# A change to a kernel

A Trainium2 kernel in raw Bass. Each change is traced through the code before it is run; then its result is given, and at the end why.

## The inputs

From the reference program:

~~~python
D_MODEL = 1024
BATCH = 1
SEQ = 1024
DEPTH = 1
DEC_BATCH = 1
DEC_SEQ = 64
PAST_LEN = 512
CHUNK = 64
D_A = 512
D_B = 512
CONV_A = 31
CONV_B = 3
D_FF = 2816
CONV_F = 3
D_IN = 2 * D_A + 3 * D_B + 2 * D_MODEL
RMS_EPS = 1e-6
LN_EPS = 1e-5
kernel_name = "gated_parallel_conv_streaming_encoder"
_drawn_inputs = setup_inputs
def setup_inputs(seed: int = 0) -> dict:
    key = jax.random.key(seed)
    ks = jax.random.split(key, 24)
    f32 = jnp.float32
    nrm = lambda k, shape, s: jax.random.normal(k, shape, f32) * s
    return {
        "x_prompt": nrm(ks[0], (BATCH, SEQ, D_MODEL), 1.0),
        "x_sample": nrm(ks[1], (DEC_BATCH, DEC_SEQ, D_MODEL), 1.0),
        "cache_conv_a": nrm(ks[2], (DEPTH, DEC_BATCH, CONV_A - 1, D_A), 0.5),
        "cache_conv_b": nrm(ks[3], (DEPTH, DEC_BATCH, CONV_B - 1, D_B), 0.5),
        "cache_ffn_conv": nrm(ks[4], (DEPTH, DEC_BATCH, CONV_F - 1, D_FF), 0.5),
        "norm1_g": 1.0 + nrm(ks[5], (DEPTH, D_MODEL), 0.02),
        "w_in": nrm(ks[6], (DEPTH, D_MODEL, D_IN), D_MODEL ** -0.5),
        "b_gate": nrm(ks[7], (DEPTH, 2 * D_MODEL), 0.02),
        "dw_a": nrm(ks[8], (DEPTH, CONV_A, D_A), CONV_A ** -0.5),
        "b_dw_a": nrm(ks[9], (DEPTH, D_A), 0.02),
        "ln_a_g": 1.0 + nrm(ks[10], (DEPTH, D_A), 0.02),
        "ln_a_b": nrm(ks[11], (DEPTH, D_A), 0.02),
        "w_a_out": nrm(ks[12], (DEPTH, D_A, D_MODEL), D_A ** -0.5),
        "dw_b": nrm(ks[13], (DEPTH, CONV_B, D_B), CONV_B ** -0.5),
        "w_b_out": nrm(ks[14], (DEPTH, D_B, D_MODEL), D_B ** -0.5),
        "w_o": nrm(ks[15], (DEPTH, D_MODEL, D_MODEL), D_MODEL ** -0.5),
        "norm2_g": 1.0 + nrm(ks[16], (DEPTH, D_MODEL), 0.02),
        "w_up": nrm(ks[17], (DEPTH, D_MODEL, 2 * D_FF), D_MODEL ** -0.5),
        "dw_f": nrm(ks[18], (DEPTH, CONV_F, D_FF), CONV_F ** -0.5),
        "w_down": nrm(ks[19], (DEPTH, D_FF, D_MODEL), D_FF ** -0.5),
        "final_g": 1.0 + nrm(ks[20], (D_MODEL,), 0.02),
    }
def setup_inputs(seed=0):
    import zlib
    import numpy as np
    out = dict(_drawn_inputs(seed))
    spreads = {}
    factors = {'b_gate': 8.0,
     'b_dw_a': 4.783,
     'ln_a_g': 7.39,
     'ln_a_b': 8.0,
     'norm2_g': 2.858,
     'final_g': 8.677,
     'cache_conv_b': 3.299}
    for name, (base, spread) in spreads.items():
        noise = np.random.default_rng([zlib.crc32(name.encode()), seed]).standard_normal(out[name].shape)
        drawn = base * np.exp(spread * noise) if base else spread * noise
        out[name] = __import__('jax').numpy.asarray(drawn.astype(out[name].dtype))
    for name, factor in factors.items():
        out[name] = (out[name] * factor).astype(out[name].dtype)
    return out
~~~

## The kernel

This version passes the check below. Parts that the changes do not touch are left out, as marked.

~~~python
from contextlib import ExitStack
import concourse.bass as bass
from concourse import mybir
F32 = mybir.dt.float32
F32R = mybir.dt.float32r
ALU = mybir.AluOpType
ACT = mybir.ActivationFunctionType
P = 128
CHUNKS = 3
def streaming_encoder(nc: bass.Bass, ins, outs):
    D = ins["x_prompt"].shape[2]
    NP = ins["x_prompt"].shape[1]
    NS = ins["x_sample"].shape[1]
    TAPS_A, DA = ins["dw_a"].shape[1:]
    TAPS_B, DB = ins["dw_b"].shape[1:]
    TAPS_F, DF = ins["dw_f"].shape[1:]
    RMS_EPS, LN_EPS = 1e-6, 1e-5
    KD, KA, KB, KF = D // P, DA // P, DB // P, DF // P
    HA, H = TAPS_A - 1, TAPS_B - 1
    assert TAPS_F == TAPS_B == 3 and KA == KB == 4 and KD == 8 and KF % 2 == 0
    P0 = 2 * H
    S0 = P0 + NP
    W = S0 + NS
    CW = W // CHUNKS
    assert CW * CHUNKS == W and CW % 2 == 0 and CW <= 512
    UW = 2 * HA + NP + NS
    CVW = UW - HA
    US = 2 * HA + NP
    CS = HA + NP
    TILES = [(0, r, P, P0 + r) for r in range(0, NP, P)] + [(1, 0, NS, S0)]
    NT = len(TILES)
    SW = NT * P
    T3 = NT // CHUNKS
    CUTS = [P0] + [P0 + T3 * P * c for c in range(1, CHUNKS)] + [W]
# ... lines 35 to 40 left out
    N_WO = N_P2 + 2 * KD
    N_F = N_WO + KD
    G = KF // 2
    X_A, Y_A = 0, NT // 2
    X_B, Y_B = X_A + KA, Y_A + KA
    X_P1, Y_P1 = X_B + 3 * KB // 2, Y_B + 3 * KB // 2
    X_P2, Y_P2 = X_P1 + KD, Y_P1 + KD
# ... lines 48 to 54 stand in the diff
    S_LNR = S_VAR + 1
    S_XT = S_LNR + 2
    S_STATE = S_XT + NT
    S_MS = S_STATE + 1
# ... lines 59 to 64 stand in the diff
        [("dw_a", TAPS_A * KA), ("b_dw_a", KA)],
        [("cache_conv_a", HA * KA), ("cache_conv_b", H * KB)],
# ... lines 67 to 71 left out
        pack_rows.append(sum(r for _, r in pack))
        assert pack_rows[-1] <= P and n % 2 == 0
        for name, rows in pack:
# ... lines 75 to 79 left out
    def place(name, shape, dtype, offset=None):
        size = 4
        for s in shape[1:]:
            size *= s
        if offset is None:
            offset = at[0]
            at[0] += -(-size // 64) * 64
            assert at[0] <= nc.sbuf_usable_end
# ... lines 88 to 120 stand in the diff
    EB = EA + CVW
    EC = EB + SW
# ... lines 123 to 126 left out
    stream = res[:, :].rearrange("p (c n) -> p c n", c=KD)
    x_slot = [xr[:, s * D:(s + 1) * D] for s in range(3)]
# ... lines 129 to 135 stand in the diff
    ST_B = 2 * HA * KA
    ST_F = ST_B + 2 * H * KB
    def every(ap, first, count, step, k):
        return ap[:, first:first + count * step].rearrange("p (r c) -> p r c", c=step)[:, :, bass.ds(k, 1)]
# ... lines 140 to 148 stand in the diff
        x_in = [sem(f"x_in{s}") for s in range(3)]
        xr_in = [sem(f"xr_in{s}") for s in range(2)]
        params_in, g1_in, gf_in = sem("params_in"), sem("g1_in"), sem("gf_in")
        w_in = [sem("w_in0"), sem("w_in1")]
        wd_in = sem("wd_in")
        stored = sem("stored")
# ... lines 155 to 161 stand in the diff
        warm = sem("warm")
        ss_done, sq_done, silu_done, state_done = sem("ss_done"), sem("sq_done"), sem("silu_done"), sem("state_done")
        xhat_done, hist_done, u_part, tap_done = sem("xhat_done"), sem("hist_done"), sem("u_part"), sem("tap_done")
        b_step, ln_step, prod_done, stat_step = sem("b_step"), sem("ln_step"), sem("prod_done"), sem("stat_step")
        f_step, y_done = sem("f_step"), sem("y_done")
        wo_part, added_part = sem("wo_part"), sem("added_part")
        value_part, ac_part, qhi_part, qlo_part = sem("value_part"), sem("ac_part"), sem("qhi_part"), sem("qlo_part")
        last_added = sem("last_added")
        def last_wo(c):
            return (wo_part, c + 1) if c < CHUNKS - 1 else (unit_done, N_F)
        def last_wo_added(c):
            return (added_part, c + 1) if c < CHUNKS - 1 else (y_out, Y_F0)
        LAST_BANKS = 4
        TURN_BEFORE = [(1, 1), (1, 3), (1, 7), (2, 1), (2, 4), (2, 6)]
        NORM_AFTER = [(1, 4), (1, 6), (2, 2), (2, 4)]
        def rows3(ap):
            return ap.rearrange("p (c n) -> p c n", c=CHUNKS)
        def bank(b):
            return b[:, :, 0:CW]
# ... lines 181 to 186 left out
        def output_banks(t):
            b, first_bank = OUT_BANKS[t]
            return b[0:TILES[t][2], first_bank:first_bank + 2, :].rearrange("p b n -> p (b n)")
# ... lines 190 to 193 left out
        w_up_cols = ins["w_up"].rearrange("l (k p) c -> p (l k) c", p=P)
# ... lines 195 to 203 left out
        def _(sp):
# ... lines 205 to 210 left out
            def load(src, c, n0, per=0, i=0, first=False):
                s, k = n0 % 2, src.shape[1]
                if not first:
                    n = n0 + per * i
                    sp.wait_ge(wlo_done, n - 1)
                sp.dma_start(w_raw[:, s, 0:k * P].rearrange("p (k c) -> p k c", k=k),
                             src[:, :, bass.ds(c, P)]).then_inc(w_in[s], 16)
# ... lines 218 to 226 left out
            for k, pack in enumerate(PACKS):
                r = 0
                for name, rows in pack:
                    src = ins[name]
                    dims = " ".join("abcd"[:len(src.shape) - 1])
                    src = src.rearrange(f"{dims} (k p) -> ({dims} k) p", p=P)
# ... lines 233 to 242 left out
            for n0, gate, proj in ((N_P1, GB, w_b_cols), (N_P2, GA, w_a_cols)):
                with sp.Fori(1, KD // 2 + 1) as i:
                    load(w_in_cols, gate - 2 * P + 2 * P * i, n0 - 4, 4, i)
                    load(w_in_cols, gate - P + 2 * P * i, n0 - 3, 4, i)
                    load(proj, 2 * P * i - 2 * P, n0 - 2, 4, i)
                    load(proj, 2 * P * i - P, n0 - 1, 4, i)
# ... lines 249 to 263 stand in the diff
            for s, group in enumerate(("p", "s")):
                sp.dma_start(outs[f"new_conv_a_{group}"].rearrange("l b r (c p) -> (l b r c) p", p=P),
# ... lines 266 to 277 left out
        def _(pool):
# ... lines 279 to 302 left out
            pool.wait_ge(qlo_done, KB + 2 * KA)
            pool.memset(stream[:, :, 0:P0], 0.0).then_inc(pads_done, 1)
            pool.wait_ge(s_full, S_XT + NT - SKIP)
# ... lines 306 to 311 stand in the diff
                                   ALU.mult, ALU.add).then_inc(mean_done, 1)
# ... lines 313 to 316 left out
        def _(pe):
            def products(dst, w_at, a, cols, k, first, last):
                hi, lo = a
# ... lines 320 to 330 stand in the diff
                start = cols[0] - (c * CW if cuts is None else cuts[c])
# ... lines 332 to 348 stand in the diff
                    if c < len(hooks) and hooks[c]:
                        hooks[c]()
            def turn_params():
                pe.wait_ge(params_in, 16 * sum(len(p) for p in PACKS))
                pe.wait_ge(s_out, S_COLS)
                for k, rows in enumerate(pack_rows):
                    last = pe.transpose(S[:, 0, pack_at[k]:pack_at[k] + rows], packs[0:rows, k, :],
                                        ident[0:rows, 0:rows])
                last.then_inc(s_full, 1)
            def turn_input(t):
                rows = TILES[t][2]
                pe.wait_ge(xhat_done, t + 1)
                b, first_bank, free = (Y, 1, y_out) if t % 2 else (S, 0, s_out)
                if t >= 2:
                    pe.wait_ge(free, t // 2)
                for k in range(KD):
                    last = pe.transpose(b[:, first_bank + k // 4, (k % 4) * P:(k % 4) * P + rows],
# ... lines 366 to 376 left out
                def before(k):
                    if k == 0:
                        turned(need[c])
                    for t in turns.get((n, c, k), ()):
                        turn_input(t)
# ... lines 382 to 480 left out
            def ffn_in(c):
                return lambda k: pe.wait_ge(hlo_done, KD + KD * c + k + 1)
            def rms_columns():
# ... lines 484 to 486 left out
            def rms_row(part):
                def run():
                    if part == 0:
                        pe.wait_ge(stat_step, KD + 2)
# ... lines 491 to 520 stand in the diff
            pe.wait_ge(f_step, F_STEPS * (KF - 1) + 1)
            pe.wait_ge(s_out, S_FST)
            pe.transpose(S[0:2 * H * KF, 0, 0:P], state[:, ST_F:], ident[:, :]).then_inc(s_full, 1)
            def turn_output(t):
                _, _, rows, c0 = TILES[t]
# ... lines 526 to 531 left out
                for k in range(KD):
# ... lines 533 to 535 left out
                    pe.wait_ge(last_added, added)
# ... lines 537 to 544 stand in the diff
                    if (c, m) in TURN_BEFORE:
                        turn_output(TURN_BEFORE.index((c, m)))
                    j = c * KD + m
                    if j >= LAST_BANKS:
                        pe.wait_ge(last_added, j - LAST_BANKS + 1)
                    elif j < CHUNKS:
# ... lines 551 to 557 stand in the diff
        @block.scalar
        def _(act):
            act.wait_ge(const_done, 3)
            act.activation(state_rows[:, 0, 0:NT], half, ACT.Square).then_inc(warm, 1)
# ... lines 562 to 725 left out
            act.activation(state_rows[0:HA * KA, 0:2, :].rearrange("p a n -> p (a n)"), S[0:HA * KA, 0, 0:2 * P],
                           ACT.Copy).then_inc(state_done, 1)
# ... lines 728 to 789 stand in the diff
                if t >= XHAT:
# ... lines 791 to 794 left out
            def input_lo(t):
                _, _, rows, c0 = TILES[t]
# ... lines 797 to 872 left out
                def conv(a, b, done):
                    out = v_row[:, a:b]
                    dve.tensor_scalar(out, bw_in[:, a - H:b - H], col("dw_b", c), None, ALU.mult).then_inc(b_step, 1)
                    for k in range(1, TAPS_B):
                        dve.wait_ge(b_step, done + k)
                        dve.scalar_tensor_tensor(out, bw_in[:, a - H + k:b - H + k], col("dw_b", k * KB + c), out,
                                                 ALU.mult, ALU.add).then_inc(b_step, 1)
# ... lines 880 to 988 left out
            def add_residual(i, u):
                bk, out = ((X, x_out), (Y, y_out))[u]
# ... lines 991 to 998 left out
            with dve.Fori(0, KD // 2 - 1) as i:
                for u in range(2):
                    split_lo(N_WO + 2 + u, 2, i)
# ... lines 1002 to 1008 stand in the diff
                part = slice(c * CW, (c + 1) * CW)
                dve.wait_ge(*last_wo(c))
                dve.tensor_tensor(stream[:, KD - 1, part], Y[:, c, 0:CW], stream[:, KD - 1, part],
                                  ALU.add).then_inc(last_wo_added(c)[0], 1)
                for k in range(KD):
# ... lines 1014 to 1033 stand in the diff
                    dve.scalar_tensor_tensor(out, src, col("dw_f", k * KF + f), out,
                                             ALU.mult, ALU.add).then_inc(f_step, 1)
            def conv(f, k):
                if k:
                    dve.wait_ge(f_step, F_STEPS * f + 1 + k)
                conv_tap(f, k, P0, W)
# ... lines 1040 to 1046 stand in the diff
                    conv_tap(f, small, S0, S0 + H)
# ... lines 1048 to 1113 stand in the diff
            dve.wait_ge(f_step, F_STEPS * KF)
            for c in range(CHUNKS):
                part = slice(CUTS[c], CUTS[c + 1])
# ... lines 1117 to 1123 stand in the diff
                dve.scalar_tensor_tensor(out_rows[0:rows, t, :], output_banks(t), rs[0:rows, t:t + 1],
                                         gf_row[0:rows, :], ALU.mult, ALU.mult).then_inc(y_done, 1)
            dve.wait_ge(gf_in, 16)
            for c in range(CHUNKS):
# ... lines 1128 to 1134 stand in the diff
                    if (c, m) in NORM_AFTER:
                        final_norm(NORM_AFTER.index((c, m)))
            for t in range(len(NORM_AFTER), NT):
                final_norm(t)
_INS = ["x_prompt", "x_sample", "cache_conv_a", "cache_conv_b", "cache_ffn_conv", "norm1_g", "w_in", "b_gate",
# ... lines 1140 to 1143 left out
def kernel(**inputs):
# ... lines 1145 to 1154 left out
        depth, batch, rows, width = inputs[f"cache_{name}"].shape
        shapes[f"new_{name}_p"] = (depth, inputs["x_prompt"].shape[0], rows, width)
        shapes[f"new_{name}_s"] = (depth, batch, rows, width)
    ins = {n: nc.dram_tensor(f"in_{n}", arrays[f"in_{n}"].shape, F32, kind="ExternalInput").ap() for n in _INS}
# ... lines 1159 to 1162 left out
~~~

## The check

Each version is built for the chip and then run in the instruction-level simulator with its race detector on. The run must end, and the outputs must be finite and agree with the reference within bounds. A version can fail by a data race, a semaphore race, a deadlock, NaN or inf, wrong values, a read of memory that it has not written, or a refusal by the build. The simulator fills memory that was never written with NaN and refuses most reads of bytes that still belong to an earlier tile.

## Change 1, to the kernel above

~~~diff
--- before.py
+++ after.py
@@ -48,7 +48,7 @@
     X_WO, Y_WO = X_P2 + KD, Y_P2 + KD
     X_F0, Y_F0 = X_WO + KD // 2, Y_WO + KD // 2
     X_F1, Y_F1 = X_F0 + 2, Y_F0 + 2
-    X_DL = X_F1 + 6 * (G - 1)
+    X_DL = X_F1 + 2 * (G - 1)
     S_COLS = (NT + 1) // 2
     S_MEAN = S_COLS + 1
     S_VAR = S_MEAN + 2
@@ -59,6 +59,13 @@
     S_R2 = S_MS + 1
     S_FST = S_R2 + 2
     S_END = S_FST + 1
+    HN, MH, MW = (W - P0) // 2, KD // 2, KD // 2 * P
+    assert 2 * HN == W - P0 and HN % 4 == 0 and HN // 2 >= 256 and 2 * MW == D
+    M1, M2, M3, M4, M5, M6, M7 = range(7)
+    DOWN = [(m, j) for m in range(MH) for j in (M5, M1, M6, M2, M7, M3, M4)]
+    ND = len(DOWN)
+    RING = [CHUNKS + 1, 2 * CHUNKS, CHUNKS - 1, 0]
+    assert CHUNKS == 3 and ND % len(RING) == 0
     SKIP = (NT + 1) // 2
     Q_F = KB + 2 * KA
     PACKS = [
@@ -88,33 +95,27 @@
         return nc.alloc_sbuf_tensor_at(name, shape, dtype, offset=offset), offset
     h_hi, h_at = place("h_hi", [P, KD, W], F32R)
     h_lo, _ = place("h_lo", [P, KD, W], F32R)
-    q_hi, _ = place("q_hi", [P, KA, W], F32R)
-    q_lo, _ = place("q_lo", [P, KA, W], F32R)
-    mid, mid_at = place("mid", [P, KD * W], F32)
-    res, _ = place("res", [P, KD * W], F32)
-    w_raw, _ = place("w_raw", [P, 2, KD * P], F32)
-    w_hi, _ = place("w_hi", [P, 2, KD * P], F32R)
-    w_lo, _ = place("w_lo", [P, 2, KD * P], F32R)
-    t0, _ = place("t0", [P, W], F32)
-    t1, _ = place("t1", [P, W], F32)
-    xr, _ = place("xr", [P, 3 * D], F32)
     cols, _ = place("cols", [P, NC], F32)
     ident, _ = place("ident", [P, P], F32)
     ones, _ = place("ones", [P, P], F32)
     state, _ = place("state", [P, 2 * H * (KB + KF) + 2 * HA * KA], F32)
     state_rows, _ = place("state_rows", [P, 4, P], F32)
     stats, _ = place("stats", [P, 64], F32)
+    q_hi, q_at = place("q_hi", [P, KA, W], F32R)
+    q_lo, _ = place("q_lo", [P, KA, W], F32R)
+    mid, mid_at = place("mid", [P, KD * W], F32)
+    res, _ = place("res", [P, KD * W], F32)
+    w_raw, w_raw_at = place("w_raw", [P, 2, KD * P], F32)
+    w_hi, _ = place("w_hi", [P, 2, KD * P], F32R)
+    w_lo, w_lo_at = place("w_lo", [P, 2, KD * P], F32R)
+    t0, _ = place("t0", [P, W], F32)
+    t1, _ = place("t1", [P, W], F32)
+    xr, _ = place("xr", [P, 3 * D], F32)
     U_AT = KD * W - KA * UW
     u_in = mid[:, U_AT:].rearrange("p (c n) -> p c n", c=KA)
     merged = mid[:, :].rearrange("p (c n) -> p c n", c=KD)
     XHAT = 4
     assert XHAT * D <= U_AT
-    wd_raw = mid[:, 0:2 * D]
-    wd_hi, _ = place("wd_hi", [P, 2, D], F32R, mid_at + 4 * 2 * D)
-    wd_lo, _ = place("wd_lo", [P, 2, D], F32R, mid_at + 4 * 4 * D)
-    rb2 = mid[:, 6 * D:6 * D + W]
-    gf_row = mid[:, 6 * D + SW:7 * D + SW]
-    assert 7 * D + SW <= KD * W
     out_rows, _ = place("out_rows", [P, NT, D], F32, h_at)
     cv = res[:, 0:KA * CVW].rearrange("p (c n) -> p c n", c=KA)
     EA = KA * CVW
@@ -129,7 +130,45 @@
     sq = [xr[:, 0:CVW], xr[:, SW:SW + CVW]]
     diag = xr[:, SW:2 * SW]
     sq2 = xr[:, 0:SW]
-    sl, ac = xr[:, 0:W], xr[:, W:2 * W]
+    here = [q_at]
+    def stack(name, shape, dtype, over=None):
+        size = 4
+        for n in shape[1:]:
+            size *= n
+        offset = here[0]
+        if over is None:
+            here[0] += -(-size // 32) * 32
+            assert here[0] <= nc.sbuf_usable_end
+        else:
+            offset = over
+        return nc.alloc_sbuf_tensor_at(name, shape, dtype, offset=offset), offset
+    qk, qk_at = stack("qk", [P, 2, W], F32)
+    qk_lo, _ = stack("qk_lo", [P, 2, W], F32R, qk_at)
+    qt, qt_at = stack("qt", [P, 3, HN], F32)
+    qt_lo, _ = stack("qt_lo", [P, 3, HN], F32R, qt_at)
+    qb_hi, qb_at = stack("qb_hi", [P, 7, HN], F32R)
+    sum7, _ = stack("sum7", [P, MH, HN], F32)
+    wk, wk_at = stack("wk", [P, 4, MW], F32)
+    wk_lo, _ = stack("wk_lo", [P, 4, MW], F32R, wk_at)
+    ws, ws_at = stack("ws", [P, 3, MW], F32)
+    ws_lo, _ = stack("ws_lo", [P, 3, MW], F32R, ws_at)
+    wb_hi, wb_at = stack("wb_hi", [P, 7, MW], F32R)
+    assert here[0] <= mid_at + 4 * KD * W
+    wf_lo, _ = stack("wf_lo", [P, 2, KD * P], F32R, w_raw_at)
+    here[0] = w_lo_at
+    tf0, _ = stack("tf0", [P, W], F32)
+    tf1, _ = stack("tf1", [P, W], F32)
+    rb2_t, _ = stack("rb2", [P, W], F32)
+    sum1, _ = stack("sum1", [P, MH, HN], F32)
+    sum6, _ = stack("sum6", [P, MH, HN], F32)
+    qf_hi, _ = stack("qf_hi", [P, 2, W], F32R, qk_at)
+    qf_lo, _ = stack("qf_lo", [P, 2, W], F32R, qb_at)
+    ac_t, _ = stack("ac", [P, W], F32, qt_at)
+    wd_hi, _ = stack("wd_hi", [P, 2, D], F32R, wb_at)
+    gf_t, _ = stack("gf_row", [P, D], F32, ws_at)
+    sq_out, _ = stack("sq_out", [P, D], F32, h_at + 4 * NT * D)
+    rb2, sl, ac, gf_row = rb2_t[:, :], tf1[:, :], ac_t[:, :], gf_t[:, :]
+    wd_raw = wk[:, :, :].rearrange("p b c -> p (b c)")
     ss, ms, rs = stats[:, 0:NT], stats[:, NT:2 * NT], stats[:, 2 * NT:3 * NT]
     m9, r9 = stats[:, 3 * NT:4 * NT], stats[:, 4 * NT:5 * NT]
     half = stats[:, 5 * NT:6 * NT]
@@ -140,9 +179,8 @@
     def col(name, k):
         return cols[:, bass.ds(C[name] + k, 1)]
     with ExitStack() as ctx:
-        X = ctx.enter_context(nc.psum_tensor("X", [P, CHUNKS, 512], F32))
-        Y = ctx.enter_context(nc.psum_tensor("Y", [P, CHUNKS, 512], F32))
-        S = ctx.enter_context(nc.psum_tensor("S", [P, 2, 512], F32))
+        XYS = ctx.enter_context(nc.psum_tensor("XYS", [P, 2 * CHUNKS + 2, 512], F32))
+        X, Y, S = XYS[:, 0:CHUNKS, :], XYS[:, CHUNKS:2 * CHUNKS, :], XYS[:, 2 * CHUNKS:, :]
         S_flat = S[:, :, :].rearrange("p b n -> p (b n)")
         def sem(name):
             return ctx.enter_context(nc.semaphore(name))
@@ -155,7 +193,9 @@
         x_out, y_out, s_out = sem("x_out"), sem("y_out"), sem("s_out")
         unit_done, down_done, s_full, xt_done = sem("unit_done"), sem("down_done"), sem("s_full"), sem("xt_done")
         whi_done, wlo_done = sem("whi_done"), sem("wlo_done")
-        wdhi_done, wdlo_done = sem("wdhi_done"), sem("wdlo_done")
+        wdhi_done, wdlo_done, ws_done = sem("wdhi_done"), sem("wdlo_done"), sem("ws_done")
+        qt_done, qbhi_done, qblo_done = sem("qt_done"), sem("qbhi_done"), sem("qblo_done")
+        sums_zero, down_added, block_done = sem("sums_zero"), sem("down_added"), sem("block_done")
         hhi_done, hlo_done = sem("hhi_done"), sem("hlo_done")
         qhi_done, qlo_done = sem("qhi_done"), sem("qlo_done")
         const_done, mean_done, rs_done, pads_done = sem("const_done"), sem("mean_done"), sem("rs_done"), sem("pads_done")
@@ -249,15 +289,31 @@
             with sp.Fori(0, KD // 2) as i:
                 load(w_o_cols, 2 * P * i, N_WO, 2, i)
                 load(w_o_cols, 2 * P * i + P, N_WO + 1, 2, i)
-            with sp.Fori(0, G) as i:
-                load(w_up_cols, 2 * P * i, N_F, 4, i)
-                load(w_up_cols, DF + 2 * P * i, N_F + 1, 4, i)
-                load(w_up_cols, 2 * P * i + P, N_F + 2, 4, i)
-                load(w_up_cols, DF + 2 * P * i + P, N_F + 3, 4, i)
-                sp.wait_ge(hlo_done, KD)
+            def load_up(c, n0, i=0, in_place=True):
+                s = n0 % 2
+                if in_place:
+                    sp.wait_ge(unit_done, n0 - 1 + 4 * i)
+                else:
+                    sp.wait_ge(wlo_done, n0 - 1)
+                sp.dma_start(w_raw[:, s, :].rearrange("p (k c) -> p k c", k=KD),
+                             w_up_cols[:, :, bass.ds(c, P)]).then_inc(w_in[s], 16)
+            def load_down(i):
                 sp.dma_start(wd_raw.rearrange("p (k c) -> p k c", k=2),
                              w_down_rows[bass.ds(i, 1), :, :, :].rearrange("g p k c -> p (g k) c")
                              ).then_inc(wd_in, 16)
+            load_up(0, N_F, in_place=False)
+            load_up(DF, N_F + 1, in_place=False)
+            load_up(P, N_F + 2)
+            sp.wait_ge(hlo_done, KD)
+            load_down(0)
+            load_up(DF + P, N_F + 3)
+            with sp.Fori(1, G) as i:
+                load_up(2 * P * i, N_F, i)
+                load_up(DF + 2 * P * i, N_F + 1, i)
+                load_up(2 * P * i + P, N_F + 2, i)
+                sp.wait_ge(down_done, ND * i)
+                load_down(i)
+                load_up(DF + 2 * P * i + P, N_F + 3, i)
             sp.dma_start(gf_row, ins["final_g"].rearrange("(a d) -> a d", a=1).to_broadcast([P, D])).then_inc(gf_in, 16)
             n_out = 0
             sp.wait_ge(s_out, S_STATE + 1)
@@ -306,6 +362,11 @@
             pool.memset(sq2, 0.0).then_inc(stat_step, 1)
             pool.wait_ge(s_out, S_MS + 1)
             pool.tensor_tensor(r9, m9, half, ALU.pow).then_inc(rs_done, 1)
+            pool.wait_ge(hlo_done, KD)
+            pool.memset(sum7[:, :, :], 0.0).then_inc(sums_zero, 1)
+            pool.wait_ge(s_out, S_R2 + 2)
+            for total in (sum1, sum6):
+                pool.memset(total[:, :, :], 0.0).then_inc(sums_zero, 1)
             for t, (_, _, rows, _) in enumerate(TILES):
                 pool.wait_ge(ss_done, NT + t + 1)
                 pool.tensor_scalar(ms[0:rows, t:t + 1], ss[0:rows, t:t + 1], 1.0 / D, RMS_EPS,
@@ -320,11 +381,11 @@
                 for p, (w, act) in enumerate(((w_at[0], hi), (w_at[0], lo), (w_at[1], hi))):
                     done = pe.matmul(dst, w, act[:, k, cols[0]:cols[1]], start=(first and p == 0), stop=(last and p == 2))
                 return done
-            def unit_weights(slot, k):
-                return w_hi[:, slot, k * P:(k + 1) * P], w_lo[:, slot, k * P:(k + 1) * P]
+            def unit_weights(slot, k, lo=w_lo):
+                return w_hi[:, slot, k * P:(k + 1) * P], lo[:, slot, k * P:(k + 1) * P]
             def third(c):
                 return (P0 if c == 0 else c * CW), (c + 1) * CW
-            def chunk(b, c, slot, k_tiles, hi, lo, before=None, cuts=None, pads=False):
+            def chunk(b, c, slot, k_tiles, hi, lo, before=None, cuts=None, pads=False, w_low=w_lo):
                 cols = third(c) if cuts is None else (cuts[c], cuts[c + 1])
                 if pads:
                     cols = (c * CW, cols[1])
@@ -332,17 +393,18 @@
                 for k in range(k_tiles):
                     if before:
                         before(k)
-                    last = products(b[:, c, start:start + cols[1] - cols[0]], unit_weights(slot, k), (hi, lo), cols, k,
-                                    k == 0, k == k_tiles - 1)
+                    last = products(b[:, c, start:start + cols[1] - cols[0]], unit_weights(slot, k, w_low), (hi, lo),
+                                    cols, k, k == 0, k == k_tiles - 1)
                 return last
-            def unit(n0, per, i, free, uses, k_tiles, hi, lo, hooks=(), before=None, part=None, cuts=None):
+            def unit(n0, per, i, free, uses, k_tiles, hi, lo, hooks=(), before=None, part=None, cuts=None, w_low=w_lo,
+                     order=range(CHUNKS)):
                 slot = n0 % 2
                 b = (X, Y)[slot]
                 pe.wait_ge(wlo_done, n0 + 1 + per * i)
                 pe.wait_ge(free, uses)
-                for c in range(CHUNKS):
-                    last = chunk(b, c, slot, k_tiles, hi, lo, before and before(c), cuts)
-                    if c == CHUNKS - 1:
+                for c in order:
+                    last = chunk(b, c, slot, k_tiles, hi, lo, before and before(c), cuts, w_low=w_low)
+                    if c == order[-1]:
                         last.then_inc(unit_done, 1)
                     elif part:
                         last.then_inc(part, 1)
@@ -491,30 +553,47 @@
                     pe.wait_ge(s_out, S_R2 + part)
                     row_of(diag, part)()
                 return run
-            unit(N_F, 0, 0, x_out, X_F0, KD, h_hi, h_lo, (None, None, rms_columns), before=ffn_in)
-            unit(N_F + 1, 0, 0, y_out, Y_F0, KD, h_hi, h_lo, (rms_row(0), rms_row(1)))
-            unit(N_F + 2, 0, 0, x_out, X_F0 + 1, KD, h_hi, h_lo)
-            unit(N_F + 3, 0, 0, y_out, Y_F0 + 1, KD, h_hi, h_lo)
+            unit(N_F, 0, 0, x_out, X_F0, KD, h_hi, h_lo, (None, None, rms_columns), before=ffn_in, w_low=wf_lo)
+            unit(N_F + 1, 0, 0, y_out, Y_F0, KD, h_hi, h_lo, (rms_row(0), rms_row(1)), w_low=wf_lo)
+            unit(N_F + 2, 0, 0, x_out, X_F0 + 1, KD, h_hi, h_lo, w_low=wf_lo)
+            unit(N_F + 3, 0, 0, y_out, Y_F0 + 1, KD, h_hi, h_lo, w_low=wf_lo)
             def down_weights(k, m):
-                return wd_hi[:, k, m * P:(m + 1) * P], wd_lo[:, k, m * P:(m + 1) * P]
+                return wd_hi[:, k, m * P:(m + 1) * P], wk_lo[:, 2 * k + m // MH, m % MH * P:(m % MH + 1) * P]
+            W_AT = {M1: (wk_lo, 0, 0), M7: (wk_lo, 1, 1), M2: (wk_lo, 2, 2), M4: (wk_lo, 3, 3),
+                    M5: (ws_lo, 0, 4), M6: (ws_lo, 1, 5), M3: (ws_lo, 2, 6)}
+            Q_AT = {M1: (qk_lo, 0, P0, 0), M7: (qk_lo, 0, P0 + HN, 1), M2: (qk_lo, 1, P0, 2), M3: (qk_lo, 1, P0 + HN, 3),
+                    M5: (qt_lo, 0, 0, 4), M6: (qt_lo, 1, 0, 5), M4: (qt_lo, 2, 0, 6)}
+            def block_product(idx, m, j):
+                w_low, w_k, w_h = W_AT[j]
+                q_low, q_k, q_0, q_h = Q_AT[j]
+                rows = slice(m * P, (m + 1) * P)
+                for c in range(2):
+                    a, b = c * HN // 2, (c + 1) * HN // 2
+                    dst = XYS[:, RING[idx % len(RING)] + c, 0:HN // 2]
+                    pe.matmul(dst, wb_hi[:, w_h, rows], qb_hi[:, q_h, a:b], start=True, stop=False)
+                    pe.matmul(dst, wb_hi[:, w_h, rows], q_low[:, q_k, q_0 + a:q_0 + b], start=False, stop=False)
+                    last = pe.matmul(dst, w_low[:, w_k, rows], qb_hi[:, q_h, a:b], start=False, stop=True)
+                last.then_inc(down_done, 1)
             def down(group, x_use, y_use):
-                pe.wait_ge(wdlo_done, group + 1)
-                pe.wait_ge(qlo_done, KB + 2 * KA + 2 * group + 2)
-                for m in range(KD):
-                    b, free, uses = ((Y, y_out, y_use), (X, x_out, x_use))[m % 2]
-                    pe.wait_ge(free, uses + m // 2)
-                    for c in range(CHUNKS):
-                        for k in range(2):
-                            last = products(b[:, c, third(c)[0] - c * CW:CW], down_weights(k, m), (q_hi, q_lo),
-                                            third(c), k, k == 0, k == 1)
-                    last.then_inc(down_done, 1)
+                pe.wait_ge(wdlo_done, 2 * group + 2)
+                pe.wait_ge(qblo_done, 4 * group + 4)
+                pe.wait_ge(y_out, y_use)
+                pe.wait_ge(s_out, S_R2 + 2)
+                for idx, (m, j) in enumerate(DOWN):
+                    if idx == 2:
+                        pe.wait_ge(x_out, x_use)
+                    if idx >= len(RING):
+                        pe.wait_ge(down_added, ND * group + idx - len(RING) + 1)
+                    block_product(idx, m, j)
             def ffn_units(i, **value_unit):
-                xb, yb = X_F1 - 6 + 6 * i, Y_F1 - 6 + 6 * i
-                unit(N_F, 4, i, x_out, xb, KD, h_hi, h_lo)
+                xb, yb = X_F1 - 2 + 2 * i, Y_F1 - 2 + 2 * i
+                unit(N_F, 4, i, x_out, xb, KD, h_hi, h_lo, w_low=wf_lo)
                 down(i - 1, xb + 1, yb)
-                unit(N_F + 1, 4, i, y_out, yb + 4, KD, h_hi, h_lo)
-                unit(N_F + 2, 4, i, x_out, xb + 5, KD, h_hi, h_lo)
-                unit(N_F + 3, 4, i, y_out, yb + 5, KD, h_hi, h_lo, **value_unit)
+                pe.wait_ge(down_added, ND * i - 3)
+                unit(N_F + 1, 4, i, y_out, yb, KD, h_hi, h_lo, w_low=wf_lo, order=(1, 2, 0),
+                     before=lambda c: (lambda k: pe.wait_ge(down_added, ND * i)) if c == 0 else None)
+                unit(N_F + 2, 4, i, x_out, xb + 1, KD, h_hi, h_lo, w_low=wf_lo)
+                unit(N_F + 3, 4, i, y_out, yb + 1, KD, h_hi, h_lo, w_low=wf_lo, **value_unit)
             with pe.Fori(1, G - 1) as i:
                 ffn_units(i)
             ffn_units(G - 1, part=value_part, cuts=CUTS)
@@ -537,8 +616,8 @@
                     last = pe.transpose(b[0:rows, first_bank + k // 4, (k % 4) * P:(k % 4 + 1) * P],
                                         stream[:, k, c0:c0 + rows], ident[:, :])
                 last.then_inc(xt_done, 1)
-            pe.wait_ge(wdlo_done, G)
-            pe.wait_ge(qlo_done, Q_F + 2 * G - 1)
+            pe.wait_ge(wdlo_done, 2 * (G - 1) + 1)
+            pe.wait_ge(qlo_done, Q_F + 1)
             for c in range(CHUNKS):
                 pe.wait_ge(qlo_part, c + 1)
                 for m in range(KD):
@@ -551,7 +630,7 @@
                         pe.wait_ge(x_out, X_DL)
                     for k in range(2):
                         last = products((X, Y)[j % LAST_BANKS // CHUNKS][:, j % LAST_BANKS % CHUNKS, 0:CUT_LEN[c]],
-                                        down_weights(k, m), (q_hi, q_lo), (CUTS[c], CUTS[c + 1]), k, k == 0, k == 1)
+                                        down_weights(k, m), (qf_hi, qf_lo), (CUTS[c], CUTS[c + 1]), k, k == 0, k == 1)
                     last.then_inc(down_done, 1)
             for t in range(NT - T3, NT):
                 turn_output(t)
@@ -728,62 +807,79 @@
             act.activation(state_rows[0:2 * H * KB, 2, :], S[0:2 * H * KB, 0, 2 * P:3 * P], ACT.Copy).then_inc(s_out, 1)
             def silu(f):
                 act.wait_ge(f_step, F_STEPS * f + F_STEPS - 1)
-                act.activation(sl, t1[:, :], ACT.Silu).then_inc(silu_done, 1)
-            def ffn_hi(f, u, out, use):
-                act.wait_ge(out, use)
-                act.activation(q_hi[:, u, :], ac, ACT.Copy).then_inc(qhi_done, 1)
-            def split_down(g):
-                act.wait_ge(wd_in, 16 * g + 16)
-                act.wait_ge(down_done, KD * g)
+                act.activation(sl, tf1[:, :], ACT.Silu).then_inc(silu_done, 1)
+            def ffn_hi(use):
+                act.wait_ge(y_out, use)
+                act.activation(qf_hi[:, 0, :], ac, ACT.Copy).then_inc(qhi_done, 1)
+            def split_down():
+                act.wait_ge(wd_in, 16 * G)
+                act.wait_ge(down_done, ND * (G - 1))
                 act.activation(wd_hi[:, :, :].rearrange("p k c -> p (k c)"), wd_raw, ACT.Copy).then_inc(wdhi_done, 1)
+            def down_blocks_hi(g):
+                act.wait_ge(ws_done, 4 * g + 4)
+                act.activation(wb_hi[:, 0:4, :], wk[:, :, :], ACT.Copy).then_inc(wdhi_done, 1)
+                act.activation(wb_hi[:, 4:7, :], ws[:, :, :], ACT.Copy).then_inc(wdhi_done, 1)
+            def value_hi(g, u, use):
+                act.wait_ge(y_out, use)
+                if u == 0:
+                    act.activation(qb_hi[:, 0, :], qk[:, 0, P0:P0 + HN], ACT.Copy).then_inc(qbhi_done, 1)
+                    act.wait_ge(qt_done, 4 * g + 1)
+                    act.activation(qb_hi[:, 4, :], qt[:, 0, :], ACT.Copy).then_inc(qbhi_done, 1)
+                else:
+                    act.activation(qb_hi[:, 2:4, :].rearrange("p b n -> p (b n)"), qk[:, 1, P0:W],
+                                   ACT.Copy).then_inc(qbhi_done, 1)
+                    act.wait_ge(qt_done, 4 * g + 2)
+                    act.activation(qb_hi[:, 1, :], qk[:, 0, P0 + HN:W], ACT.Copy).then_inc(qbhi_done, 1)
+                    act.wait_ge(qt_done, 4 * g + 4)
+                    act.activation(qb_hi[:, 5:7, :], qt[:, 1:3, :], ACT.Copy).then_inc(qbhi_done, 1)
             split_hi(N_F + 2)
             copy_row(rb2, S_R2, 0, 1.0, W)
             copy_row(rb2, S_R2, 1, 1.0, W)
             silu(0)
             split_hi(N_F + 3)
-            split_down(0)
-            ffn_hi(0, 0, y_out, Y_F0 + 1)
+            value_hi(0, 0, Y_F0 + 1)
+            down_blocks_hi(0)
             split_hi(N_F + 4)
             silu(1)
             split_hi(N_F + 5)
-            ffn_hi(1, 1, y_out, Y_F0 + 2)
+            value_hi(0, 1, Y_F0 + 2)
             with act.Fori(1, G - 1) as i:
-                yb = Y_F1 - 6 + 6 * i
+                yb = Y_F1 - 2 + 2 * i
                 split_hi(N_F + 2, 4, i)
                 silu(2 * i)
                 split_hi(N_F + 3, 4, i)
-                split_down(i)
-                ffn_hi(2 * i, 0, y_out, yb + 5)
+                value_hi(i, 0, yb + 1)
+                act.wait_ge(down_done, ND * i)
+                down_blocks_hi(i)
                 split_hi(N_F + 4, 4, i)
                 silu(2 * i + 1)
                 split_hi(N_F + 5, 4, i)
-                ffn_hi(2 * i + 1, 1, y_out, yb + 6)
+                value_hi(i, 1, yb + 2)
             i = G - 1
-            yb = Y_F1 - 6 + 6 * i
             split_hi(N_F + 2, 4, i)
             silu(2 * i)
             split_hi(N_F + 3, 4, i)
-            split_down(i)
-            ffn_hi(2 * i, 0, y_out, yb + 5)
+            split_down()
+            ffn_hi(Y_F1 - 1 + 2 * i)
             silu(2 * i + 1)
             for c in range(CHUNKS):
                 act.wait_ge(ac_part, c + 1)
-                act.activation(q_hi[:, 1, CUTS[c]:CUTS[c + 1]], ac[:, CUTS[c]:CUTS[c + 1]], ACT.Copy).then_inc(qhi_part, 1)
+                act.activation(qf_hi[:, 1, CUTS[c]:CUTS[c + 1]], ac[:, CUTS[c]:CUTS[c + 1]], ACT.Copy).then_inc(qhi_part, 1)
             act.wait_ge(s_full, S_FST + 1 - SKIP)
             act.activation(state_rows[0:2 * H * KF, 3, :], S[0:2 * H * KF, 0, 0:P], ACT.Copy).then_inc(s_out, 1)
             for t, (_, _, rows, _) in enumerate(TILES):
                 act.wait_ge(xt_done, NT + t + 1)
                 act.wait_ge(ss_done, NT + t)
-                act.activation(t0[0:rows, 0:D], output_banks(t), ACT.Square,
+                act.activation(sq_out[0:rows, :], output_banks(t), ACT.Square,
                                accum_out=ss[0:rows, t:t + 1]).then_inc(ss_done, 1)
         @block.vector
         def _(dve):
             def sub(out, full, hi, done):
                 dve.tensor_tensor(out, full, hi.bitcast(F32), ALU.subtract).then_inc(done, 1)
-            def split_lo(n0, per=0, i=0, k_tiles=KD):
+            def split_lo(n0, per=0, i=0, k_tiles=KD, lo=w_lo):
                 s, n = n0 % 2, k_tiles * P
                 dve.wait_ge(whi_done, n0 + 1 + per * i)
-                sub(w_lo[:, s, 0:n], w_raw[:, s, 0:n], w_hi[:, s, 0:n], wlo_done)
+                sub(lo[:, s, 0:n], w_raw[:, s, 0:n], w_hi[:, s, 0:n], wlo_done)
             def normalise(t):
                 rows = TILES[t][2]
                 dve.wait_ge(rs_done, t + 1)
@@ -1002,7 +1098,7 @@
                     add_residual(i, u)
                     add_squares(i, u)
             i = KD // 2 - 1
-            split_lo(N_WO + 2, 2, i)
+            split_lo(N_WO + 2, 2, i, lo=wf_lo)
             add_residual(i, 0)
             add_squares(i, 0)
             for c in range(CHUNKS):
@@ -1014,20 +1110,23 @@
                     dve.wait_ge(hhi_done, NT + KD + c * KD + k + 1)
                     dve.scalar_tensor_tensor(h_lo[:, k, part], stream[:, k, part], col("norm2_g", k),
                                              h_hi[:, k, part].bitcast(F32), ALU.mult, ALU.subtract).then_inc(hlo_done, 1)
-            split_lo(N_WO + 3, 2, i)
+            split_lo(N_WO + 3, 2, i, lo=wf_lo)
             add_squares(i, 1)
             moments(S_MS, D, RMS_EPS)
             diagonals(stat_step, NT + 2)
-            def gate(f, n, use):
+            dve.tensor_tensor(stream[:, 0:MH, P0 + HN:W], stream[:, 0:MH, P0 + HN:W], stream[:, MH:KD, P0 + HN:W],
+                              ALU.subtract).then_inc(block_done, 1)
+            def gate(f, n):
                 dve.wait_ge(unit_done, n + 1)
-                dve.tensor_tensor(rows3(t0[:, :]), bank(X), rows3(rb2), ALU.mult).then_inc(x_out, 1)
+                dve.tensor_tensor(rows3(tf0[:, :]), bank(X), rows3(rb2), ALU.mult).then_inc(x_out, 1)
+            def keep_state(f, use):
                 dve.wait_ge(x_out, use + 1)
                 for s, c0 in enumerate((P0 + NP - H, W - H)):
                     st = dve.tensor_copy(every(state, ST_F + s * H * KF, H, KF, f),
-                                         t0[:, c0:c0 + H].rearrange("p (r a) -> p r a", a=1))
+                                         tf0[:, c0:c0 + H].rearrange("p (r a) -> p r a", a=1))
                 st.then_inc(f_step, 1)
             def conv_tap(f, k, a, b):
-                out, src = t1[:, a:b], t0[:, a - H + k:b - H + k]
+                out, src = tf1[:, a:b], tf0[:, a - H + k:b - H + k]
                 if k == 0:
                     dve.tensor_scalar(out, src, col("dw_f", f), None, ALU.mult).then_inc(f_step, 1)
                 else:
@@ -1040,7 +1139,7 @@
                 if k < TAPS_F - 1:
                     return
                 dve.wait_ge(f_step, F_STEPS * f + 1 + TAPS_F)
-                dve.tensor_copy(t0[:, S0 - H:S0].rearrange("p (r a) -> p r a", a=1),
+                dve.tensor_copy(tf0[:, S0 - H:S0].rearrange("p (r a) -> p r a", a=1),
                                 every(cols, C["cache_ffn_conv"], H, KF, f)).then_inc(f_step, 1)
                 for small in range(TAPS_F):
                     dve.wait_ge(f_step, F_STEPS * f + 2 + TAPS_F + small)
@@ -1048,66 +1147,112 @@
             def scale_silu(f):
                 dve.wait_ge(silu_done, KA + 1 + f)
                 dve.tensor_tensor(sl, sl, rb2, ALU.mult).then_inc(f_step, 1)
-            def value(f, n):
+            def value(f, n, dst):
                 dve.wait_ge(f_step, F_STEPS * f + F_STEPS)
                 dve.wait_ge(unit_done, n + 1)
-                dve.tensor_tensor(rows3(ac), bank(Y), rows3(sl), ALU.mult).then_inc(y_out, 1)
-            def ffn_lo(f, u):
-                dve.wait_ge(qhi_done, Q_F + f + 1)
-                sub(q_lo[:, u, :], ac, q_hi[:, u, :], qlo_done)
-            def split_down(g):
-                dve.wait_ge(wdhi_done, g + 1)
-                sub(wd_lo[:, :, :].rearrange("p k c -> p (k c)"), wd_raw,
+                dve.tensor_tensor(rows3(dst), bank(Y), rows3(sl), ALU.mult).then_inc(y_out, 1)
+            def ffn_lo():
+                dve.wait_ge(qhi_done, Q_F + 1)
+                sub(qf_lo[:, 0, :], ac, qf_hi[:, 0, :], qlo_done)
+            def split_down():
+                dve.wait_ge(wdhi_done, 2 * (G - 1) + 1)
+                sub(wk_lo[:, :, :].rearrange("p b c -> p (b c)"), wd_raw,
                     wd_hi[:, :, :].rearrange("p k c -> p (k c)"), wdlo_done)
-            def add_down(g, m):
-                bk, out = ((Y, y_out), (X, x_out))[m % 2]
-                dve.wait_ge(down_done, KD * g + m + 1)
-                x = rows3(stream[:, m, :])
-                dve.tensor_tensor(x, bank(bk), x, ALU.add).then_inc(out, 1)
-            split_lo(N_F + 2)
-            dve.wait_ge(s_out, S_R2 + 2)
-            gate(0, N_F, X_F0)
-            for k in range(TAPS_F):
-                conv(0, k)
-            split_lo(N_F + 3)
-            scale_silu(0)
-            value(0, N_F + 1)
-            split_down(0)
-            ffn_lo(0, 0)
-            split_lo(N_F + 4)
-            gate(1, N_F + 2, X_F0 + 1)
-            for k in range(TAPS_F):
-                conv(1, k)
-            split_lo(N_F + 5)
-            scale_silu(1)
-            value(1, N_F + 3)
-            ffn_lo(1, 1)
-            def ffn_group(i, last=False):
-                xb = X_F1 - 6 + 6 * i
-                gate(2 * i, N_F + 4 * i, xb)
-                split_lo(N_F + 2, 4, i)
-                conv(2 * i, 0)
-                for m in range(KD):
-                    add_down(i - 1, m)
-                    if m + 1 < TAPS_F:
-                        conv(2 * i, m + 1)
-                    if m == 4:
-                        scale_silu(2 * i)
-                split_lo(N_F + 3, 4, i)
-                split_down(i)
-                value(2 * i, N_F + 1 + 4 * i)
-                ffn_lo(2 * i, 0)
-                if not last:
-                    split_lo(N_F + 4, 4, i)
-                gate(2 * i + 1, N_F + 2 + 4 * i, xb + 5)
+            B11, B12, B21, B22 = (qk[:, k, P0 + n * HN:P0 + (n + 1) * HN] for k in range(2) for n in range(2))
+            T1, T2, T4, T3 = qt[:, 0, :], qt[:, 1, :], qt[:, 2, :], B12
+            A11, A21, A12, A22 = (wk[:, n, :] for n in range(4))
+            S1, S2, S4, S3 = ws[:, 0, :], ws[:, 1, :], ws[:, 2, :], A21
+            def down_sums(g):
+                dve.wait_ge(wd_in, 16 * g + 16)
+                dve.tensor_tensor(S1, A21, A22, ALU.add).then_inc(ws_done, 1)
+                dve.tensor_tensor(S3, A11, A21, ALU.subtract).then_inc(ws_done, 1)
+                dve.wait_ge(ws_done, 4 * g + 1)
+                dve.tensor_tensor(S2, S1, A11, ALU.subtract).then_inc(ws_done, 1)
+                dve.wait_ge(ws_done, 4 * g + 3)
+                dve.tensor_tensor(S4, A12, S2, ALU.subtract).then_inc(ws_done, 1)
+            def down_blocks_lo(g):
+                dve.wait_ge(wdhi_done, 2 * g + 1)
+                sub(wk_lo[:, :, :], wk[:, :, :], wb_hi[:, 0:4, :], wdlo_done)
+                dve.wait_ge(wdhi_done, 2 * g + 2)
+                sub(ws_lo[:, :, :], ws[:, :, :], wb_hi[:, 4:7, :], wdlo_done)
+            def first_sum(g, use):
+                dve.wait_ge(y_out, use)
+                dve.tensor_tensor(T1, B12, B11, ALU.subtract).then_inc(qt_done, 1)
+            def first_sum_lo(g):
+                dve.wait_ge(qbhi_done, 5 * g + 2)
+                sub(qt_lo[:, 0, :], T1, qb_hi[:, 4, :], qblo_done)
+            def other_sums(g, use):
+                dve.wait_ge(y_out, use)
+                dve.tensor_tensor(T3, B22, B12, ALU.subtract).then_inc(qt_done, 1)
+                dve.wait_ge(qt_done, 4 * g + 2)
+                dve.tensor_tensor(T2, T3, B11, ALU.add).then_inc(qt_done, 1)
+                dve.wait_ge(qt_done, 4 * g + 3)
+                dve.tensor_tensor(T4, B21, T2, ALU.subtract).then_inc(qt_done, 1)
+            def values_lo(g):
+                dve.wait_ge(qbhi_done, 5 * g + 4)
+                dve.wait_ge(qt_done, 4 * g + 4)
+                sub(qk_lo[:, 1, P0:W], qk[:, 1, P0:W], qb_hi[:, 2:4, :].rearrange("p b n -> p (b n)"), qblo_done)
+                sub(qk_lo[:, 0, P0:W], qk[:, 0, P0:W], qb_hi[:, 0:2, :].rearrange("p b n -> p (b n)"), qblo_done)
+                dve.wait_ge(qbhi_done, 5 * g + 5)
+                sub(qt_lo[:, 1:3, :], qt[:, 1:3, :], qb_hi[:, 5:7, :], qblo_done)
+            C11, C12 = stream[:, 0:MH, P0:P0 + HN], stream[:, 0:MH, P0 + HN:W]
+            C21, C22 = stream[:, MH:KD, P0:P0 + HN], stream[:, MH:KD, P0 + HN:W]
+            ADDED_TO = {M1: sum1, M2: C11, M3: C12, M4: C21, M5: C22, M6: sum6, M7: sum7}
+            def add_blocks(g):
+                for idx, (m, j) in enumerate(DOWN):
+                    dve.wait_ge(down_done, ND * g + idx + 1)
+                    x = ADDED_TO[j][:, m, :].rearrange("p (c n) -> p c n", c=2)
+                    b = RING[idx % len(RING)]
+                    dve.tensor_tensor(x, XYS[:, b:b + 2, 0:HN // 2], x, ALU.add).then_inc(down_added, 1)
+            def join_blocks():
+                def add(x, y, after):
+                    dve.wait_ge(block_done, after)
+                    dve.tensor_tensor(x, x, y, ALU.add).then_inc(block_done, 1)
+                dve.wait_ge(down_added, ND * (G - 1))
+                add(C12, C22, 1)
+                add(C11, sum1[:, :, :], 1)
+                add(sum6[:, :, :], sum1[:, :, :], 1)
+                add(C12, sum6[:, :, :], 4)
+                add(sum7[:, :, :], sum6[:, :, :], 4)
+                add(C21, sum7[:, :, :], 6)
+                add(C22, sum7[:, :, :], 6)
+            def ffn_group(i, first=False, last=False):
+                xb, yb = X_F1 - 2 + 2 * i, Y_F1 - 2 + 2 * i
+                gate(2 * i, N_F + 4 * i)
+                if not first:
+                    add_blocks(i - 1)
+                split_lo(N_F + 2, 4, i, lo=wf_lo)
+                keep_state(2 * i, xb)
+                for k in range(TAPS_F):
+                    conv(2 * i, k)
+                scale_silu(2 * i)
+                value(2 * i, N_F + 1 + 4 * i, ac if last else qk[:, 0, :])
+                split_lo(N_F + 3, 4, i, lo=wf_lo)
+                if last:
+                    split_down()
+                    ffn_lo()
+                else:
+                    first_sum(i, yb + 1)
+                    down_sums(i)
+                    first_sum_lo(i)
+                    down_blocks_lo(i)
+                    split_lo(N_F + 4, 4, i, lo=wf_lo)
+                gate(2 * i + 1, N_F + 2 + 4 * i)
+                keep_state(2 * i + 1, xb + 1)
                 for k in range(TAPS_F):
                     conv(2 * i + 1, k)
-                if not last:
-                    split_lo(N_F + 5, 4, i)
                 scale_silu(2 * i + 1)
-                if not last:
-                    value(2 * i + 1, N_F + 3 + 4 * i)
-                    ffn_lo(2 * i + 1, 1)
+                if last:
+                    join_blocks()
+                else:
+                    value(2 * i + 1, N_F + 3 + 4 * i, qk[:, 1, :])
+                    other_sums(i, yb + 2)
+                    split_lo(N_F + 5, 4, i, lo=wf_lo)
+                    values_lo(i)
+            dve.wait_ge(s_out, S_R2 + 2)
+            ffn_group(0, first=True)
+            dve.wait_ge(sums_zero, 3)
+            dve.wait_ge(block_done, 1)
             with dve.Fori(1, G - 1) as i:
                 ffn_group(i)
             ffn_group(G - 1, last=True)
@@ -1117,7 +1262,7 @@
                 dve.wait_ge(*((value_part, c + 1) if c < CHUNKS - 1 else (unit_done, N_F + 4 * G)))
                 dve.tensor_tensor(ac[:, part], Y[:, c, 0:CUT_LEN[c]], sl[:, part], ALU.mult).then_inc(ac_part, 1)
                 dve.wait_ge(qhi_part, c + 1)
-                sub(q_lo[:, 1, part], ac[:, part], q_hi[:, 1, part], qlo_part)
+                sub(qf_lo[:, 1, part], ac[:, part], qf_hi[:, 1, part], qlo_part)
             def final_norm(t):
                 rows = TILES[t][2]
                 dve.wait_ge(rs_done, NT + 2 + t + 1)
@@ -1128,7 +1273,7 @@
                 part = slice(CUTS[c], CUTS[c + 1])
                 for m in range(KD):
                     j = c * KD + m
-                    dve.wait_ge(down_done, KD * (G - 1) + j + 1)
+                    dve.wait_ge(down_done, ND * (G - 1) + j + 1)
                     dve.tensor_tensor(stream[:, m, part],
                                       (X, Y)[j % LAST_BANKS // CHUNKS][:, j % LAST_BANKS % CHUNKS, 0:CUT_LEN[c]],
                                       stream[:, m, part], ALU.add).then_inc(last_added, 1)
~~~

### Trace

1. The hunks in order, with W=1092, P0=4, CW=364, NT=9, G=11.
 - Constants: `X_DL`, HN=544, MH=4, MW=512, ND=28, `RING`=[4,6,2,0].
 - SBUF: q/mid/res/w/t/xr move behind the small tensors. `stack` overlays qk, qt, qb_hi, sum7, wk, ws, wb_hi on q+mid, `wf_lo` on w_raw, and tf0, tf1, rb2, sum1, sum6 from w_lo on.
 - PSUM: one tensor XYS, with X banks 0-2, Y 3-5, S 6-7.
 - Semaphores for sums, blocks and adds.
 - SP: `load_up`, `load_down`. Pool: three memsets.
 - PE: `w_low`, `order`, seven block products per down group.
 - ACT and DVE: splits, sums, `add_blocks`, `join_blocks`; a plain down for the last group only.

2. Space. First stack: 8736+6528+15232+8704+8192+6144+14336 = 67872, against 34944+34944 = 69888, so the printed assert holds. Second: 3*4384+2*8704 = 30560 from `w_lo_at`, where w_lo, t0, t1 and xr took 8192+4416+4416+12288 = 29312. The top rises 1248 bytes. `NC` and the start of `at` are left out, so the total cannot be formed. This stays a small risk.

3. Algebra. wk blocks are A11, A21, A12, A22 (k-major, then half of m). S1=A21+A22, S3=A11-A21, S2=S1-A11, S4=A12-S2; T1=B12-B11, T3=B22-B12, T2=T3+B11, T4=B21-T2. The products in `W_AT` and `Q_AT` are A11B11, A12B21, S4B22, A22T4, S1T1, S2T2, S3T3. C12 starts as C12-C22. `join_blocks` gives C12+M3+M5+M1+M6, C11+M1+M2, C21+M4+M1+M6+M7 and C22+M5+M1+M6+M7. With this sign of T4 these are right. Its waits 1,1,1,4,4,6,6 match block_done counts of 1 at the start and 2..8 after each add.

4. Counts per group: qt_done 4, qbhi_done 2+3=5, qblo_done 1+3=4, ws_done 4, wdhi_done 2, wdlo_done 2. The last group waits for wdlo_done 21 after 20 from ten groups. x_out: group 10 starts at X_F1+18 and ends at X_F1+20 = `X_DL`. All agree.

5. Weights in place. `split_lo(..., lo=wf_lo)` writes over w_raw, so the next load must follow the PE. Unit N_F+2 waits for unit_done N_F+1, meaning unit N_F, the last reader of slot 0, is done. In the loop i=1, unit N_F+4 waits for N_F+3, so unit N_F+2 is done. `load_down(i)` waits for down_done 28*i, so wk_lo is free. gf_row over ws comes after down_done 280. Closed.

6. Overlays. sum7 covers part of q_lo and mid; Pool waits for hlo_done KD, which needs merged complete and so the units that read q. sum1 and sum6 cover sq2 and diag; Pool waits for s_out S_R2+2, after both rows were copied. tf0 over w_lo is written after unit_done N_F+1, when all w_lo readers are done. qf_hi, qf_lo and ac in the last group follow `add_blocks(9)`, which waited for down_done 280. Closed.

7. PSUM ring order, i=1. Unit N_F+4 fills X; idx 0 uses banks 4,5 after y_out; idx 1 uses 6,7 after s_out; idx 2 uses 2,3 and idx 3 uses 0,1 after `pe.wait_ge(x_out, x_use)`, that is, after `gate(2)`. From idx 4 on, down_added idx-3 frees the pair. Unit N_F+5 takes Y chunks 1,2 (banks 4,5) after down_added 25, whose last user is idx 24, and chunk 0 (bank 3) after 28. Unit N_F+6 comes later on PE, so bank 0 is free of adds. No collision and no cycle.

8. Which columns are written and read? `third(c)` gives chunk 0 the columns 4..363, and `start = cols[0] - c*CW` is 4, so an FFN unit never writes X[:, 0, 0:4]. `gate` reads `bank(X)`, which is `b[:, :, 0:CW]`, columns 0..363, and writes all of tf0. Then `conv_tap(f, k, P0, W)` reads `tf0[:, a - H + k:...]`: tap 0 at column 4 reads tf0[2], tap 1 at column 4 reads tf0[3], and tap 0 at column 5 reads tf0[3]. The prompt has no cache, so tf0[2:4] must be zero.

9. Is anything else zeroing tf0[2:4]? The printed `gate`, `keep_state`, `conv_tap` and `conv` write only the whole gate output, state columns, tf1, and tf0[S0-H:S0]. `gate` overwrites the pad every time from X. So the zeros must lie in X bank 0, columns 2..3. The earlier `chunk` has a `pads` option that starts at column c*CW over zero activation columns (its call is left out), and every printed unit starts at 4. The former `down` also kept them, with `b[:, c, third(c)[0] - c * CW:CW]`, which is 4..363 for chunk 0.

10. Does the new down keep them? `dst = XYS[:, RING[idx % len(RING)] + c, 0:HN // 2]`. For idx 3, RING is 0 and c=0: bank 0, columns 0..271, which is X[:, 0, 0:272]. The first matmul has start=True and overwrites. idx 27 (m=3, M4) is the last writer. Columns 0..3 then hold real products for block tokens 0..3, not zeros.

11. Follow it. Group 1: `gate(2)` read X before idx 3, so f=2 still has the zeros. Then down(0) spoils columns 0..3. Unit N_F+6 writes columns 4.. of bank 0 only. The has_written clearing changes bits, not data, as the Trainium skill's PSUM page says. `gate(3)` reads M4 values at columns 2,3. In group 2, `gate(4)` reads them again, and every later group, group 10 included, does the same.

12. Could rb2 cancel them? It is a per-column factor from `r9 = m9 ** half` and the diagonal. `stream[:, :, 0:P0]` is zero, so a pad's mean square is about RMS_EPS=1e-6 and its factor about 1000 (the inner lines of `moments` are left out). That enlarges the spill. A zero factor would have to come from an unseen line, and nothing printed makes one. Y's columns 0..3 are spoiled too, but `qk` is read only from P0 and the last products start at `CUTS[0]`, also P0, so that is harmless.

13. Effect. Prompt tokens 0 and 1 get a wrong convolution in FFN channel tiles 3..21. Silu of a large finite number times the value stays finite, goes through the down products and reaches `y`. The saved conv state is taken at columns 1026.. and 1090.., so it stays right. Nothing becomes NaN.

14. Weighing. Waits, ring reuse and algebra close; the space growth of 1248 bytes is an unproved minor risk. The loss of X's zero pad happens on every schedule from group 1 on, with all accesses ordered, so neither the race detector nor the build should object. Forecast: the run ends, and the comparison fails on finite wrong rows for the first two prompt tokens.

Verdict before the run: it gives wrong values (chance of passing: 5 in 100).

### Result

The version read memory that it had not written, or went out of bounds.

~~~text
RuntimeError: Attempt to read data for sbuf tensor tf1_81 (id: 38) accessed memory that's potentially conflicting with
  - w_lo_63 (line 95, 
~~~

## Trying a fix

The message, cut after `w_lo_63`, says that a read of `tf1` meets bytes still belonging to `w_lo`. `tf0` takes 4384 bytes from `w_lo_at`, so `tf1` starts at byte 4384, inside the 8192 of `w_lo`. `conv_tap` writes `tf1` only from P0=4, yet `silu` reads `tf1[:, :]`; columns 0..3 were never written under that name. The line placing `tf1` there set it off; the old `t1` was a tensor of its own. A repair must write those columns once: `silu` and `scale_silu` then keep them zero, and the whole-row `value` can stay. Steps 8 to 11 hold a second fault: `dst` of `block_product` spoils the zero columns 0..3 of bank 0 that `gate` reads. Starting the products and their reads at P0 keeps them, as the former `down` did.

~~~diff
--- before.py
+++ after.py
@@ -570,5 +570,5 @@
                 for c in range(2):
                     a, b = c * HN // 2, (c + 1) * HN // 2
-                    dst = XYS[:, RING[idx % len(RING)] + c, 0:HN // 2]
+                    dst = XYS[:, RING[idx % len(RING)] + c, P0:P0 + HN // 2]
                     pe.matmul(dst, wb_hi[:, w_h, rows], qb_hi[:, q_h, a:b], start=True, stop=False)
                     pe.matmul(dst, wb_hi[:, w_h, rows], q_low[:, q_k, q_0 + a:q_0 + b], start=False, stop=False)
@@ -1204,5 +1204,5 @@
                     x = ADDED_TO[j][:, m, :].rearrange("p (c n) -> p c n", c=2)
                     b = RING[idx % len(RING)]
-                    dve.tensor_tensor(x, XYS[:, b:b + 2, 0:HN // 2], x, ALU.add).then_inc(down_added, 1)
+                    dve.tensor_tensor(x, XYS[:, b:b + 2, P0:P0 + HN // 2], x, ALU.add).then_inc(down_added, 1)
             def join_blocks():
                 def add(x, y, after):
@@ -1251,4 +1251,5 @@
                     values_lo(i)
             dve.wait_ge(s_out, S_R2 + 2)
+            dve.memset(tf1[:, 0:P0], 0.0)
             ffn_group(0, first=True)
             dve.wait_ge(sums_zero, 3)
~~~

The memset follows the Vector engine's wait for `unit_done` N_F, so the last `w_lo` reader of slot 1 is done, and the `f_step` increments that `silu` awaits come after it on that engine. No count changes. Block products now fill columns 4..275 of each bank, within 512, and leave 0..3 alone. The open risks are that the memset carries no increment of its own, and that another overlay or ordering fault was hidden by the early stop. Chance of passing: 77 in 100.

The patched version passed the check.

The run confirms that the three edits together pass; it tested none alone, and the patched version was not run on a chip. The memset gives the read bytes an owner and ends the refused read. The try's "must" is too strong: starting the reads of `tf1`, and then also those of `ac` and `qf_hi` in `ffn_hi` and `ffn_lo`, at `P0` would avoid the unwritten columns without a write. Moving products and adds to `P0` removes the fault of steps 8 to 11, though that `X` held zeros there rests on left-out lines. No part of the change or overlap is given up, and no wait is added.

## Why change 1 failed

The rule comes from the check's text: most reads of bytes that still belong to an earlier tensor are refused; here one was, even though their values reach no output. Before the change `t1` had its own bytes in this phase; which line filled its first four columns is not printed.

For a chip the memset changes nothing in the outputs, so for the refused read the patch only quiets the check. The block products and block sums read `qk` from `P0`, and the last products begin at `CUTS[0]`, also `P0`.

The second fault has another rule: a `start=True` matmul overwrites what it addresses, and a later one leaves the columns outside its own output alone. In the kernel before the change the printed FFN units that fill `X`, and `down`, wrote its chunk 0 from column 4, which protected the pad.

The trace in hindsight. Step 6 failed. It said "tf0 over w_lo is written after unit_done N_F+1" and closed the overlays without taking up `tf1`. Ordering against old `w_lo` readers was checked; whether each column read had been written under the new name was not. The printed write range `P0, W` beside the full read `tf1[:, :]`, with 4384 < 8192, showed it. Step 9 even listed a writer of `tf1`, `conv_tap`, and did not apply its range to the reader. Its "every printed unit starts at 4" is also false for the last value unit: with `cuts=CUTS` its `start` for chunk 0 is `CUTS[0] - CUTS[0]`, which is 0. That unit fills `Y`, so the argument about `X` is not touched. Step 14's "the run ends" was therefore false: `silu(0)` comes before any down group.

The fault of steps 8 to 13 is a likely later one. It follows from the printed code if `X` held zeros in its pad, which left-out lines decide, and no run shows it by itself. The patched version lacks it: the products and adds use columns 4..275, so `X[:, 0, 0:4]` survives. The sums in steps 2 to 5 recount correctly.

To carry over. When a scratch tensor becomes an overlay on an older one, compare the full column range of each reader with the ranges written under the new name before it, pad columns included, even if their values never reach an output.
